# A change to a kernel

A Trainium2 kernel in Tile. Each change is traced through the code before it is run; then its result is given, and at the end why.

## The inputs

From the reference program:

~~~python
D_MODEL = 1024
BATCH = 1
SEQ = 256
DEPTH = 2
CTX_LEN = 256
GRID_W = 64
N_EVEN = (DEPTH + 1) // 2
N_ODD = DEPTH // 2
ALPHA = (2.0 * DEPTH) ** 0.25
BETA = (8.0 * DEPTH) ** -0.25
N_MOD = 9
D_FF = 2816
LN_EPS = 1e-6
D_FOURIER = D_MODEL // 2
FOURIER_GROUPS = 8
D_HYENA = D_MODEL // 2
HY_ORDER = 2
HY_SHORT = 3
HY_EMB = 33
HY_HID = 64
HY_FAST_DECAY = 0.3
HY_SLOW_DECAY = 1.5
HY_TARGET = 1e-2
EV_IN = D_FOURIER + (HY_ORDER + 1) * D_HYENA
CHUNK = 64
GLA_HEADS = 4
GLA_DK = D_MODEL // 16
GLA_DV = D_MODEL // 8
GLA_RANK = 16
GLA_TAU = 16.0
D_GLA = GLA_HEADS * GLA_DV
HG_HEADS = 4
HG_D = 128
D_HG = HG_HEADS * HG_D
OD_SIZES = (GLA_HEADS * GLA_DK, GLA_HEADS * GLA_DK, D_GLA, D_GLA, GLA_RANK, GLA_RANK,
            D_HG, D_HG, D_HG, D_HG, D_HG)
OD_IN = sum(OD_SIZES)
kernel_name = 'hybrid_fourier_hyena_gla_hgrn2_prefix_dit'
_drawn_inputs = setup_inputs
def setup_inputs(seed: int = 0) -> dict:
    key = jax.random.key(seed)
    ks = iter(jax.random.split(key, 28))
    D = D_MODEL
    def nrm(shape, scale):
        return jax.random.normal(next(ks), shape, jnp.float32) * scale
    return {
        'x': nrm((BATCH, SEQ, D), 1.0),
        'c': nrm((BATCH, D), 1.0),
        'ctx': nrm((BATCH, CTX_LEN, D), 1.0),
        'c_ctx': nrm((D,), 1.0),
        'mod_w': nrm((DEPTH, D, N_MOD * D), D ** -0.5),
        'mod_b': nrm((DEPTH, N_MOD * D), 0.02),
        'ffn_w_in': nrm((DEPTH, 2, D, 2 * D_FF), D ** -0.5),
        'ffn_w_out': nrm((DEPTH, 2, D_FF, D), D_FF ** -0.5 * BETA),
        'ln_g': 1.0 + nrm((DEPTH, 3, D), 0.02),
        'ln_b': nrm((DEPTH, 3, D), 0.02),
        'ev_w_in': nrm((N_EVEN, D, EV_IN), D ** -0.5),
        'ev_w_out': nrm((N_EVEN, D_FOURIER + D_HYENA, D), (D_FOURIER + D_HYENA) ** -0.5 * BETA),
        'hy_conv_w': nrm((N_EVEN, HY_SHORT, 3 * D_HYENA), HY_SHORT ** -0.5),
        'hy_conv_b': nrm((N_EVEN, 3 * D_HYENA), 0.02),
        'hy_w1': nrm((N_EVEN, HY_EMB, HY_HID), HY_EMB ** -0.5),
        'hy_b1': nrm((N_EVEN, HY_HID), 0.02),
        'hy_w2': nrm((N_EVEN, HY_HID, HY_HID), HY_HID ** -0.5),
        'hy_b2': nrm((N_EVEN, HY_HID), 0.02),
        'hy_w3': nrm((N_EVEN, HY_HID, 2 * HY_ORDER * D_HYENA), HY_HID ** -0.5),
        'hy_freq': 1.0 + nrm((N_EVEN, HY_HID), 0.02),
        'hy_skip': nrm((N_EVEN, HY_ORDER, D_HYENA), 1.0),
        'od_w_in': nrm((N_ODD, D, OD_IN), D ** -0.5),
        'od_w_out': nrm((N_ODD, D_GLA + D_HG, D), (D_GLA + D_HG) ** -0.5 * BETA),
        'gla_a_up': nrm((N_ODD, 2, GLA_RANK, GLA_HEADS * GLA_DK), GLA_RANK ** -0.5),
        'gla_a_b': nrm((N_ODD, 2, GLA_HEADS * GLA_DK), 0.02),
        'gla_norm_g': 1.0 + nrm((N_ODD, GLA_DV), 0.02),
        'hg_lb': nrm((DEPTH, D_HG), 0.1),
        'hg_norm_g': 1.0 + nrm((N_ODD, HG_D), 0.02),
    }
def setup_inputs(seed=0):
    import zlib
    import numpy as np
    out = dict(_drawn_inputs(seed))
    spreads = {}
    factors = {'ctx': 2.955,
     'hy_conv_b': 6.292,
     'hy_b1': 8.0,
     'hy_b2': 8.0,
     'hy_freq': 8.0,
     'gla_a_b': 8.0,
     'gla_norm_g': 8.0,
     'hg_lb': 5.137,
     'hg_norm_g': 8.0}
    for name, (base, spread) in spreads.items():
        noise = np.random.default_rng([zlib.crc32(name.encode()), seed]).standard_normal(out[name].shape)
        drawn = base * np.exp(spread * noise) if base else spread * noise
        out[name] = jnp.asarray(drawn.astype(out[name].dtype))
    for name, factor in factors.items():
        out[name] = (out[name] * factor).astype(out[name].dtype)
    return out
~~~

## The kernel

This version passes the check below. Parts that the changes do not touch are left out, as marked.

~~~python
from contextlib import ExitStack
import numpy as np
import concourse.bass as bass
import concourse.tile as tile
from concourse import mybir
from concourse._compat import with_exitstack
F32 = mybir.dt.float32
F32R = mybir.dt.float32r
BF16 = mybir.dt.bfloat16
I32 = mybir.dt.int32
AF = mybir.ActivationFunctionType
ALU = mybir.AluOpType
PSUM = bass.MemoryType.PSUM
DRAM = bass.MemoryType.DRAM
P = 128
D = 1024
KD = D // P
L = 256
# ... lines 19 to 22 left out
ALPHA = 4.0 ** 0.25
EPS = 1e-6
# ... lines 25 to 30 left out
GATE_ROW = {(0, 2): 0, (0, 5): 1, (0, 8): 2, (1, 2): 3, (1, 5): 4, (1, 8): 5}
COL_OF = {0: 0, 1: 1, 3: 2, 4: 3, 6: 4, 7: 5}
class Stream:
    def __init__(self, nc, pool, tag, bufs, spare, ahead_load, ahead_split):
        self.nc, self.pool, self.tag, self.bufs, self.spare = nc, pool, tag, bufs, spare
        self.units = []
        self.raw, self.split = {}, {}
        self.n_load = self.n_split = self.pos = 0
        self.ahead_load, self.ahead_split = ahead_load, ahead_split
    def add(self, src, split=True, spare=False, pool=False):
# ... lines 41 to 52 left out
    def split_to(self, i):
        while self.n_split <= min(i, len(self.units) - 1):
            j = self.n_split
            self.load_to(j + self.ahead_load)
            src, split, spare, pool = self.units[j]
            if split:
                w = self.raw.pop(j)
                if spare:
                    hi, lo = self.spare([P, 1024], F32R, "hi"), self.spare([P, 1024], F32R, "lo")
                else:
                    hi = self.pool.tile([P, 1024], F32R, tag="whi", name=f"whi{j}")
                    lo = self.pool.tile([P, 1024], F32R, tag="wlo", name=f"wlo{j}")
                self.nc.scalar.copy(hi, w)
                self.nc.vector.tensor_tensor(lo, w, hi.bitcast(F32), op=ALU.subtract)
                self.split[j] = (hi, lo)
            self.n_split += 1
    def split_spare(self, i):
        while self.n_split <= i and self.n_split < len(self.units) and self.units[self.n_split][2]:
            self.split_to(self.n_split)
    def get(self, limit=1 << 30):
        i = self.pos
        self.split_to(max(i, min(i + self.ahead_split, limit - 1)))
        self.load_to(self.n_split - 1 + self.ahead_load)
        self.pos += 1
        return self.split.pop(i) if self.units[i][1] else self.raw.pop(i)
# ... lines 78 to 80 left out
def g_(n, d):
    SEEN[n] = G0.get(n, d)
    return G.get(n, G0.get(n, d))
FL0 = {'tl00': 0, 'tl30': 1, 'tl10': 1, 'c0': 1, 'xT31': 0, 'tl21': 0, 'xT01': 0, 'tl20': 0, 'w3': 1, 'te11': 0, 'fl10': 1, 'w0': 1, 'xT20': 0, 'te01': 1, 'te10': 0, 'xT21': 0, 'te21': 1, 'fl00': 0, 'xT11': 0, 'te20': 1, 'te31': 1, 'w1': 1, 'tl01': 0, 'xT10': 0, 'c1': 0, 's20': 1, 'tl11': 1, 's21': 0, 'te30': 0, 'xT00': 0, 'fl01': 1, 'tl31': 1, 'fl11': 1, 'xT30': 0, 'ab1': 0, 'w2': 1, 'ab0': 1}
class Flags:
    def get(self, n, d):
        return g_("F" + n, int(FL0.get(n, d)))
# ... lines 88 to 96 left out
def kernel_body(ctx: ExitStack, tc: tile.TileContext, a, out, stop=None):
# ... lines 98 to 100 left out
    wp = ctx.enter_context(tc.tile_pool(name="wp", bufs=3))
    sp = ctx.enter_context(tc.tile_pool(name="sp", bufs=31))
    hp = ctx.enter_context(tc.tile_pool(name="hp", bufs=1))
    tp = ctx.enter_context(tc.tile_pool(name="tp", bufs=4))
    ps = ctx.enter_context(tc.tile_pool(name="ps", bufs=8, space=PSUM))
# ... lines 106 to 108 left out
    def S(shape, dt=F32, name="s"):
        count[0] += 1
        return sp.tile(shape, dt, tag="s", name=f"{name}{count[0]}")
    def H(shape, dt=F32, name="h"):
        count[0] += 1
        return tp.tile(shape, dt, tag="h", name=f"{name}{count[0]}", bufs=5)
# ... lines 115 to 117 left out
    def PS(name="ps"):
        count[0] += 1
        return ps.tile([P, 512], F32, tag="ps", name=f"{name}{count[0]}")
    ws = Stream(nc, wp, "raw", 3, S, 2, 2)
    ms = Stream(nc, wp, "mraw", None, S, 2, 0)
    bg = []
    def step(n=1):
        for _ in range(n):
            while bg:
                try:
                    next(bg[0])
                    break
                except StopIteration:
                    bg.pop(0)
    def flush():
        while bg:
            step()
    def run(*gens):
        for g in gens:
            for _ in g:
                pass
    def run_some(g, n):
        for _ in range(n):
            next(g, None)
    def chain(*gens):
        for g in gens:
            yield from g
    def zipped(*gens):
        gens = list(gens)
        while gens:
            for g in list(gens):
                try:
                    next(g)
                except StopIteration:
                    gens.remove(g)
            yield
# ... lines 154 to 173 left out
    def split(dst_hi, dst_lo, src, lo_eng=None):
        act.copy(dst_hi, src)
        (lo_eng or dve).tensor_tensor(dst_lo, src, dst_hi.bitcast(F32), op=ALU.subtract)
# ... lines 177 to 197 left out
    gates = []
# ... lines 199 to 220 left out
    hT = {}
# ... lines 222 to 225 left out
    def load_ln(ln, l, n, gate, streams=2):
        ln.append(bcast(a["ln_g"][l, n:n + 1, :], "lng"))
        yield
        ln.append(bcast(a["ln_b"][l, n:n + 1, :], "lnb"))
        ln.append([])
        for s in range(streams):
            yield
            ln[2].append(bcast(gate_d[gate, s:s + 1, :], "gate"))
        yield
# ... lines 235 to 304 left out
    key = ["s"]
# ... lines 306 to 327 left out
    def new_hT():
        t = hp.tile([P, KD, 2, T], F32R, tag="hT", name=f"hT{count[0]}")
        for k in range(KD):
            hT[k] = t[:, k]
        hT["all"] = t
    def transposed(g, xn):
        pt = PS("ptr")
# ... lines 335 to 337 left out
    def to_hT(t, g, xn, l, m, pt=None, eng=None):
        s = t // 2
        if pt is None:
            pt = transposed(g, xn)
# ... lines 342 to 358 left out
    def close(t, y, gate, g, b, ax, eps, nxt, late=False, fine=False):
        yield from post_ln(t, y, gate, g, b, ax, eps, fine)
        if nxt is None:
            return
        xn = {}
        yield from norm(t, xn)
        if "all" not in hT:
            new_hT()
        tr = zipped(to_hT(t, 0, xn[t], *nxt), to_hT(t, 1, xn[t], *nxt))
        if late:
            pend[t] = tr
        else:
            yield from tr
# ... lines 372 to 374 left out
    def mm3(o, wh, wl, xh, xl, start, stop):
        pe.matmul(o, lhsT=wh, rhs=xh, start=start, stop=False)
        pe.matmul(o, lhsT=wh, rhs=xl, start=False, stop=False)
        pe.matmul(o, lhsT=wl, rhs=xh, start=False, stop=stop)
# ... lines 379 to 383 left out
    def tok_mm(y, w, lhs, k, t, nk):
        hh, hl = lhs(k, t)
# ... lines 386 to 388 left out
    def tok_out(lhs, nk, tiles, fill=None, tail=0, done=None, cuts=None, hmajor=False):
# ... lines 390 to 393 left out
        def mm(t, w, k, i):
            hh, hl = lhs(k, t)
            c = cols[t][i]
            mm3(y[t][i], hh, hl, w[0][:, c], w[1][:, c], k == 0, k == nk - 1)
# ... lines 398 to 406 left out
        held = {}
        last = ws.pos + tail
        limit = last
# ... lines 410 to 442 left out
    def tm_head(tiles, done, n=1):
        w = {}
        todo = None
        limit = ws.pos + 4 * n
        k0 = key[0]
# ... lines 448 to 484 left out
        for _ in range(n):
            pe.matmul(wm[:, 0:P], lhsT=ones, rhs=ones, start=True, stop=True)
    def to_features(dst, pairs, h):
        yield
        pt = PS("pt")
# ... lines 490 to 497 left out
        for kp in range(4):
# ... lines 499 to 505 left out
    def ffn(l, i, extra=(), head=None):
# ... lines 507 to 514 left out
        for f in range(2, KF):
            if f % 2 == 0:
                for s in range(2):
                    hs[s][f // 2] = S([P, 2, 2, L], F32R, name="hh")
            if f == 5 and stop == "head":
                return hs
            pa, pu = PS("pa"), PS("pu")
            fm_unit(pa)
            if todo:
                run(todo)
                todo = None
            step(1)
            fm_unit(pu)
            step(1 + f % 2)
            sa = H([P, T], name="sa")
            act.activation(sa, pa, AF.Silu)
            dve.tensor_tensor(sa, sa, pu, op=ALU.mult)
            for s in range(2):
                h = hs[s][f // 2][:, f % 2]
                split(h[:, 0], h[:, 1], sa[:, L * s:L * s + L], gp)
        return hs
    def ffn_close(l, i, hs, nxt):
        ln = []
        loads = load_ln(ln, l, 2 * i, GATE_ROW[l, 8 if i else 2])
        def lhs(k, t):
            h = hs[t // 2][k // 2][:, k % 2]
            c = slice(P * (t % 2), P * (t % 2) + P)
            return h[:, 0, c], h[:, 1, c]
        def fill(k):
            if k % 2:
                hs[0].pop(k // 2)
                step(1)
            if k in range(10, 18, 2):
                next(loads)
        def closing(t, y, late=False):
            g, b, gates = ln
            return close(t, y, gates[t // 2], g, b, 2 * ALPHA, 4 * EPS, nxt, late, not late)
        y = tok_out(lhs, KF, (0, 1), fill)
        flush()
        hT.clear()
        k0 = key[0] = f"c{l}{i}"
        bg.append(alternate(closing(0, y[0]), closing(1, y[1])))
        def done(t, y):
            if t == 3:
                hs.clear()
            ws.split_spare(ws.pos + g_(f"{k0}a{t}", 2 * t - 3))
            if t == 3:
                flush()
            bg.append(closing(t, y, True))
            now.append(t)
        def fill(k):
            if now:
                step(g_(f"{k0}s3", 1))
            elif k >= KF - TAIL:
                step(g_(f"{k0}s2", 1))
            else:
                if k % 2:
                    hs[1].pop(k // 2)
                if k >= KF - TAIL - 3:
                    ws.split_spare(ws.pos + g_(f"{k0}b{KF - TAIL - k}", 1))
                step(g_(f"{k0}s1", 2) if k > g_(f"{k0}s0", 2) else 1)
# ... lines 576 to 578 left out
    def load_consts(src, name):
        _, m, _, n = src.shape
# ... lines 581 to 587 left out
        split(t[:, :, 0], t[:, :, 1], r)
        yield t
    def sin_layer(dst, pin, bias, freq):
        v = H([dst.shape[0], L], name="sv")
        dve.tensor_scalar(v, pin, bias, freq, op0=ALU.add, op1=ALU.mult)
        n = H([dst.shape[0], L], name="sn")
# ... lines 594 to 621 left out
    def filter_hidden(zt, w1, w2, hd, hc):
        for i, w, x, n in ((0, w1, zt, 64), (1, w2, hd[0:64, 0], P)):
            p1 = PS("p1")
            pe.matmul(p1[0:n, 0:L], lhsT=w, rhs=x, start=True, stop=True)
            yield from sin_layer(hd[0:n, i], p1[0:n, 0:L], hc[0:n, i:i + 1], hc[0:n, 2:3])
    def spectrum(o, hd, w3, win, cs, skip, T=None):
        early, T = T is not None, T or S
        sd, ab, s2 = [], [], []
        def lin(tt):
            pf = [PS("pf") for _ in range(2)]
            for dr in range(2):
                r = slice(64 * dr, 64 * dr + 64)
                pe.matmul(pf[dr], lhsT=hd[r, 1, tt:L:2], rhs=w3[r, o], start=True, stop=True)
            return pf
        def norm1():
            pn = PS("pn")
# ... lines 638 to 641 left out
            ab.clear()
            return pn
        def product(c, e):
            pk = PS("pk")
            mm3(pk, cs[:, c, 0, e], cs[:, c, 1, e], sd[e][0][:, c], sd[e][1][:, c], True, True)
            return pk
        def scale():
            pr = PS("pr")
            for j in range(4):
                pe.matmul(pr[:, P * j:P * j + P], lhsT=eb[:, j], rhs=rc, start=True, stop=True)
            rs = H([P, 512], name="rs")
# ... lines 653 to 656 left out
        if early:
            lins.append(lin(1))
            yield
        for tt in range(2):
            if tt == len(lins):
                lins.append(lin(tt))
                yield
            fb = T([P, 2, 512], name="fb")
            for dr in range(2):
                dve.tensor_tensor(fb[:, dr], lins[tt][dr], win[:, tt], op=ALU.mult)
            if tt == 0:
                gp.memset(fb[0:1, 1], 0.0)
            yield
            s2.append(T([P, 2, 512], name="s2"))
            ab.append(T([P, 2, 512], name="ab"))
            (gp if not early or FL.get(f"s2{tt}", 1) else dve).tensor_tensor(s2[tt][:, 1], fb[:, 0], fb[:, 1], op=ALU.subtract)
            dve.tensor_tensor(s2[tt][:, 0], fb[:, 0], fb[:, 1], op=ALU.add)
            if early and FL.get(f"ab{tt}", 1):
                dve.scalar_tensor_tensor(ab[tt], fb, -1.0, fb, op0=ALU.mult, op1=ALU.max)
            else:
                act.activation(ab[tt], fb, AF.Abs)
            yield
            if early and tt:
                pn = norm1()
                yield
            sd.append((S([P, 2, 512], F32R, name="fhi"), S([P, 2, 512], F32R, name="flo")))
            for c in range(2):
                split(sd[tt][0][:, c], sd[tt][1][:, c], s2[tt][:, c], (gp if FL.get(f"fl{tt}{c}", c) else dve) if early else (gp if c else dve))
            yield
        if not early:
            yield
            pn = norm1()
            yield
        rc = H([P, P], name="rc")
        dve.tensor_scalar_add(rc, pn[:, 0:P], 1e-6)
        dve.reciprocal(rc, rc)
        eb = H([P, 4, P], name="eb")
# ... lines 694 to 702 left out
        else:
            for _ in range(3):
# ... lines 705 to 707 left out
        for c, e in todo:
            pk = pks.pop((c, e), None) or product(c, e)
# ... lines 710 to 714 left out
            else:
# ... lines 716 to 718 left out
                else:
                    yield from combine(o, c, kk)
            yield
    def combine(o, c, kk):
        d = H([P, 512], name="kd")
# ... lines 724 to 729 left out
    def combine_first():
        for c in range(2):
# ... lines 732 to 735 left out
            yield from combine(0, c, kk)
    def queue_even():
        for kp in range(4):
            ws.add(a["ev_tm"][kp], True, True, g_(f"qeh{kp}", kp % 2))
        for f in range(12):
            ws.add(a["ev_in"][f], True, False, g_(f"qei{f}", 0))
        for k in range(KD):
            ws.add(a["ev_out"][P * k:P * k + P, :], True, k < 5, g_(f"qeo{k}", 0))
    def even_mixer():
# ... lines 745 to 747 left out
        at = {}
        def done_a(t, y):
            at[t] = S([P, 2, 512], F32R, name="at")
            split(at[t][:, 0], at[t][:, 1], y)
        tm_head(range(NT), done_a)
        def conv(g):
            for i in range(4):
                if i % 2 == 0:
                    pair = S([P, 2, T], name="cv")
                pu = PS("pu")
# ... lines 758 to 764 left out
                cv[g].append(pair[:, i % 2])
# ... lines 766 to 769 left out
        def tok_major(g):
            for t in range(NT):
                pt = PS("pt")
                c = L * (t // 2) + t % 2
                for f in range(4):
                    pe.transpose(pt[:, P * f:P * f + P], cv[g][f][:, c:c + L - 1:2], ident)
                if g == 0:
                    if t % 2 == 0:
                        z[t // 2] = S([P, 2, 512], name="z")
                    act.copy(z[t // 2][:, t % 2], pt)
                else:
# ... lines 781 to 783 left out
                    if g_(f"ex{g}{t}", 0):
                        dve.tensor_copy(x[t // 2][:, t % 2], pt)
                    else:
                        act.copy(x[t // 2][:, t % 2], pt)
                if t == NT - 1:
                    cv[g].clear()
# ... lines 790 to 796 left out
        def forward(o, s):
            zc = []
            for c in range(2):
                pz = [PS("pz"), PS("pz")]
# ... lines 801 to 809 left out
                zc.append(t)
# ... lines 811 to 825 left out
            for n, (yy, op) in enumerate(((y0, ALU.add), (zc, ALU.subtract), (y0, ALU.subtract), (zc, ALU.add))):
                if n % 2 == 0:
                    ys[o, s].append(S([P, 2, 512], name="yf"))
                dve.tensor_tensor(ys[o, s][n // 2][:, n % 2], yy[:, 0], yy[:, 1], op=op)
                yield
        def inverse(o, s):
            for e in range(2):
                po = PS("po")
                for c in range(2):
                    pe.matmul(po, lhsT=con["idft"][:, c, e], rhs=ys[o, s][e][:, c], start=c == 0, stop=c == 1)
                yield
                x = xg[o][s][:, e]
                if o:
                    if e == 0:
                        z2[s] = S([P, 2, 512], name="z2")
                    dve.tensor_tensor(z2[s][:, e], po, x, op=ALU.mult)
                else:
                    if e == 0:
                        z[s] = S([P, 2, 512], name="z")
                    dve.tensor_tensor(z[s][:, e], po, x, op=ALU.mult)
                if e:
                    ys.pop((o, s))
                yield
        pq, yr = {}, []
        def over_tokens(s):
            for f in range(4):
                if f not in pq:
                    pq[f] = S([P, 2, 2, L], F32R, name="pq")
                pp = PS("pp")[:, 0:L]
                for tt in range(2):
                    w, m = at[2 * s + tt][:, :, P * f:P * f + P], con["four_t"]
                    mm3(pp, w[:, 0], w[:, 1], m[:, 0, 0, tt], m[:, 0, 1, tt], tt == 0, tt == 1)
                split(pq[f][:, 0, s], pq[f][:, 1, s], pp)
                if f == 3:
                    at.pop(2 * s), at.pop(2 * s + 1)
                yield
        def over_channels():
            M = 129
            for f in range(4):
                if f % 2 == 0:
                    yr.append(S([P, 2, T], name="yr"))
                pa = PS("py")[:, 0:2 * M + 2].rearrange("p (s t) -> p s t", s=2)
                pb = PS("py")[:, 0:2 * P].rearrange("p (s t) -> p s t", s=2)
                q, m = pq.pop(f), con["four_f"]
                mm3(pa, m[:, 0, 0, 0], m[:, 0, 1, 0], q[:, 0, :, 0:M + 1], q[:, 1, :, 0:M + 1], True, True)
                mm3(pb, m[:, 0, 0, 1], m[:, 0, 1, 1], q[:, 0, :, P:], q[:, 1, :, P:], True, True)
# ... lines 872 to 877 left out
        def fourier():
            for f in range(4):
                split(hT[f][:, 0], hT[f][:, 1], yr[f // 2][:, f % 2])
                yield
        def to_yt(s):
            for g in range(2):
                pt = PS("pt")
                for f in range(2):
                    for e in range(2):
                        pe.transpose(pt[:, 256 * f + P * e:256 * f + P * e + P],
                                     z2[s][:, e, P * (2 * g + f):P * (2 * g + f) + P], ident)
                yield
                y = hT["all"][:, 4 + 2 * g:6 + 2 * g, :, L * s:L * s + L]
                y = y.rearrange("p k c (i e) -> p k c e i", e=2)
                split(y[:, :, 0], y[:, :, 1], pt.rearrange("p (f e i) -> p f e i", f=2, e=2))
                yield
        def renew():
            hT.clear()
            new_hT()
# ... lines 897 to 899 left out
        for i in range(2):
            gens[f"l{i}"], gens[f"o{i}"], gens[f"t{i}"] = load_k(i), over_tokens(i), to_yt(i)
            for s in range(2):
                gens[f"f{i}{s}"], gens[f"i{i}{s}"] = forward(i, s), inverse(i, s)
        for i, (n, g) in enumerate(consts.items()):
# ... lines 905 to 913 left out
        before, after = EVEN.split("|")
        run(go(before.split()))
        return go(after.split())
# ... lines 917 to 937 left out
    def queue_odd():
        for f in range(17):
            ws.add(a["od_fm"][f], f != 6, f < g_("SPN", 4), g_(f"qoi{f}", int(f in (1, 3, 4) or f > 5 and f % 2 == 1)))
        for n in range(4):
            for kp in range(4):
                ws.add(a["od_tm"][n, kp], True, n == 3, g_(f"qot{n}{kp}", kp % 2))
        for k in range(KD):
            ws.add(a["od_out"][P * k:P * k + P, :], True, k < 5, g_(f"qoo{k}", int(k < 5)))
    def odd_mixer():
        ab_c = Q([P, 2, 2], name="abc")
        sy.dma_start(out=ab_c, in_=a["gla_a_b"])
        aup = H([P, 2, 256], name="aup")
        sy.dma_start(out=aup, in_=a["gla_up"])
        reset = []
        for d in range(2):
            t = S([P, 2 * T], name="reset")
            sy.dma_start(out=t, in_=a["scan_reset"][d:d + 1, :].to_broadcast([P, 2 * T]))
            reset.append(t)
        masks = H([P, 2, P], I32, name="masks")
# ... lines 957 to 965 left out
        V = [{}, {}]
        def fm_lat(n):
            o = PS("ql")[:, 0:L]
            w = ws.get()
            for m, (a_, b_) in enumerate(((0, 0), (1, 0), (0, 1))):
                for k in range(KD):
                    pe.matmul(o, lhsT=w[a_][:, P * k:P * k + P], rhs=hT[k][:, b_, 0:L], start=m + k == 0, stop=m == 2 and k == KD - 1)
            step(n)
            return o
        qs = S([P, 4, L], name="qh")
        for i in range(4):
            o = fm_lat(g_(f"o{i}", 2))
            act.copy(scan_view(qs[:, i]), raster(o))
            if i == g_("od2", 0):
                due(2)
            if i == g_("of", 3):
                flush()
# ... lines 983 to 989 left out
        for i in range(2):
            z = S([P, 2, 512], name="az")
            gp.memset(z, 0.0)
            az.append(z)
        pab = PS("pab")
        w = ws.get()
        for n in range(2):
            for k in range(KD):
                j = k % 4
                pe.matmul(pab[32 * j:32 * j + 32, :], lhsT=w[:, P * k:P * k + 32], rhs=hT[k][:, n, :].bitcast(F32),
                          start=n == 0 and k < 4, stop=n == 1 and k >= 4, tile_position=(0, 32 * j))
        ab = H([P, T], name="ab")
        act.copy(ab, pab)
        E, U = [], []
        def gla_exp():
            for d in range(2):
                xb = S([P, 2, T], name="xb")
                for f in range(2):
                    pg = PS("pg")
# ... lines 1009 to 1014 left out
                E.append(xb)
                yield
            for d in range(2):
# ... lines 1018 to 1022 left out
                U.append(u)
# ... lines 1024 to 1026 left out
            E.clear()
# ... lines 1028 to 1049 left out
        bg.extend([lower_bound(), gla_exp()])
        for d in range(2):
            for i in range(4):
                j = 1 + i // 2
                pf = PS("pf")
                fm_unit(pf)
                step(g_(f"of{d}{i}", 2))
# ... lines 1057 to 1064 left out
        flush()
        bg.extend([zipped(log_scan(0, j), log_scan(1, j)) for j in (1, 2)])
        bg.append(zipped(*[chain(gla_log(d), log_scan(d, 0)) for d in range(2)]))
        kg = S([P, 2, T], name="kg")
        K[0][0] = K[1][0] = kg
        for i in range(2):
            pk = PS("pk")
            fm_unit(pk)
            step(g_(f"ok{i}", 3))
# ... lines 1074 to 1121 left out
        def states(d, j):
            tb = 0 if d == 0 else 1
            kc, dt, v = KC[d, j], DT[d, j], V[min(j, 1)]
            pt, pb = PS("pt"), PS("pb")
            for f in range(2):
                for tt in range(2):
                    pe.transpose(pt[:, 256 * f + P * tt:256 * f + P * tt + P], kc[:, f, P * tt:P * tt + P], ident)
                pe.transpose(pb[:, P * f:P * f + P], kc[:, f, L:], ident)
            kT = S([P, 6, P], name="kT")
            act.copy(kT[:, 0:4], pt.rearrange("p (n c) -> p n c", n=4))
            act.copy(kT[:, 4:6], pb[:, 0:256].rearrange("p (n c) -> p n c", n=2))
            yield
            yield
            yield
            pu = PS("pu")
            for f in range(2):
                for n in range(2 if j == 0 else 1):
                    r = slice(64 * n, 64 * n + 64) if j == 0 else slice(0, P)
                    hd = 2 * f + n if j == 0 else 2 * (j - 1) + f
                    vc = slice(P * hd, P * hd + P)
                    for tt in range(2):
                        pe.matmul(pu[r, P * f:P * f + P], lhsT=kT[:, 2 * f + tt, r], rhs=v[2 + tt][:, vc], start=tt == 0, stop=tt == 1)
                    pe.matmul(pu[r, 256 + P * f:256 + P * f + P], lhsT=kT[:, 4 + f, r], rhs=v[tb][:, vc], start=True, stop=True)
            st = S([P, 2, 2, P], name="st")
            act.copy(st[:, 0].rearrange("p f v -> p (f v)"), pu[:, 0:256])
            yield
            for f in range(2):
                dve.scalar_tensor_tensor(st[:, 1, f], st[:, 0, f], dt[:, f], pu[:, 256 + P * f:256 + P * f + P], op0=ALU.mult, op1=ALU.add)
# ... lines 1150 to 1159 stand in the diff
                qk, xx = QK[d, j], XX[d, j]
                kk = (qk if c == d else xx)[r, 1, f, P * tt:P * tt + P]
                pe.matmul(pa[d][n // 2][:, P * (n % 2) + 64 * c:P * (n % 2) + 64 * c + 64], lhsT=kk,
                          rhs=qk[r, 0, f, P * tt + 64 * c:P * tt + 64 * c + 64], start=True, stop=True)
            if j:
                yield
            z = az[turn[0] % 2]
            turn[0] += 1
            for d in range(2):
                for h in range(nh // 2):
# ... lines 1170 to 1180 stand in the diff
                    pe.matmul(oc, lhsT=am[:, P * n:P * n + P], rhs=v[tt][:, P * hd:P * hd + P], start=True, stop=False)
                for d in range(2):
                    s = 0 if (d == 0) == (tt == 0) else 1
                    for oc, n, r, hd in pair:
                        pe.matmul(oc, lhsT=XX[d, j][r, 0, f, P * tt:P * tt + P], rhs=ST[d, j][r, s, f, :],
                                  start=False, stop=d == 1)
            if j == 0:
                for h in range(2):
                    act.copy(OG[:, tt].rearrange("p (f h v) -> p h f v", f=2, h=2)[:, h],
                             po[h][:, 0:256].rearrange("p (f v) -> p f v", f=2))
            else:
                act.copy(OH[:, tt, 256 * (j - 1):256 * j], po[0][:, 0:256])
            if tt:
# ... lines 1194 to 1199 stand in the diff
                w = ws.get()
                for t in tiles:
                    tm_mm(y[t], w, kp, t)
                    step(n)
            return y
        def permute(dst, src):
            for r in range(4):
                for w in range(2):
                    p0 = 64 * (r % 2) + 32 * w
                    sy.dma_start(out=dst[r:P:4, w, :], in_=src[p0:p0 + 32, r // 2, :])
        bg.extend([zipped(operands(0, j), operands(1, j)) for j in (1, 2)])
        y = tm_group(range(NT), 1)
        vl, vc, vp = (S([P, 2, 512], name="v") for _ in range(3))
# ... lines 1213 to 1215 left out
        for t in range(2):
            act.copy(vc[:, t], y[2 + t])
            V[1][t], V[1][2 + t] = vp[:, t], vc[:, t]
        OG = S([P, 2, 512], name="OG")
        OH = S([P, 2, 512], name="OH")
        bg.append(zipped(operands(0, 0), operands(1, 0)))
        for j in (1, 2):
            bg.append(zipped(states(0, j), states(1, j)))
            bg.extend([attend(j, tt) for tt in range(2)])
        y = tm_group(range(NT), 1)
        gl_, gc_ = (S([P, 2, 512], name="vg") for _ in range(2))
        for t in range(2):
            act.copy(gl_[:, t], y[t])
            act.copy(gc_[:, t], y[2 + t])
            V[0][t], V[0][2 + t] = gl_[:, t], gc_[:, t]
        gn = H([P, 2, P], name="gn")
        for n, g in enumerate(("gla_norm_g", "hg_norm_g")):
            gp.dma_start(out=gn[:, n], in_=a[g].to_broadcast([P, P]))
        def norm_heads(o, tt, gain):
            sq = H([P, 512], name="sq")
            act.activation(sq, o[:, tt], AF.Square)
            yield
            ss = Q([P, 4], name="ss")
            dve.tensor_reduce(ss, sq.rearrange("p (h v) -> p h v", h=4), axis=mybir.AxisListType.X, op=ALU.add)
            r = Q([P, 4], name="rr")
            rpow(r, ss, EPS, 1.0 / P)
            yield
            for h in range(4):
                c = slice(P * h, P * h + P)
                dve.scalar_tensor_tensor(o[:, tt, c], o[:, tt, c], r[:, h:h + 1], gain(h), op0=ALU.mult, op1=ALU.mult)
            yield
# ... lines 1247 to 1254 stand in the diff
            act.copy(gg[:, t], y[t])
        gq = S([P, 2, 512], name="gp")
        permute(gq, gg)
        def hg_gate(tt):
            act.activation(gq[:, tt], gq[:, tt], AF.Tanh, scale=0.5)
            yield
            dve.tensor_scalar(gq[:, tt], gq[:, tt], 0.5, 0.5, op0=ALU.mult, op1=ALU.add)
            dve.tensor_tensor(OH[:, tt], OH[:, tt], gq[:, tt], op=ALU.mult)
            yield
        rest = list(bg)
# ... lines 1265 to 1283 stand in the diff
            for f in range(2):
                pt = PS("pt")
                for tt in range(2):
                    pe.transpose(pt[:, P * tt:P * tt + P], o[:, tt, P * (k + f):P * (k + f) + P], ident)
                yh, yl = hT[k + f][:, 0, 0:L], hT[k + f][:, 1, 0:L]
                act.copy(raster(yh), scan_view(pt[:, 0:L]))
                dve.tensor_tensor(raster(yl), scan_view(pt[:, 0:L]), raster(yh).bitcast(F32), op=ALU.subtract)
                yield
        def og_yt(t):
            pt = PS("pt")
            for f in range(4):
                pe.transpose(pt[:, P * f:P * f + P], OG[:, t, P * f:P * f + P], ident)
# ... lines 1296 to 1304 stand in the diff
                ws.add(a["ffn_tm"][c, kp], True, c < 2, g_(f"qlh{c}{kp}", kp % 2 if c < 2 else 0) if c < 6 else 0)
        for k in range(KF):
            ws.add(a["ffn_out"][l, i, P * k:P * k + P, :], True, KF - TAIL <= k < KF - 1)
    def ffn_lat(l, i):
        hs = {}
        def chunk():
            y = [PS("ya"), PS("yb")]
            for kp in range(4):
                w = ws.get()
                for t in range(2):
                    tm_mm(y[t], w, kp, t)
                step(1)
            return y
        def gated(c, t, pa, pu, n):
            if t == 0:
                for f in range(0, n, 2):
                    hs[2 * c + f // 2] = S([P, 2, 2, L], F32R, name="hl")
            h = H([P, 512], name="ht")
            act.activation(h[:, 0:P * n], pa, AF.Silu)
            dve.tensor_tensor(h[:, 0:P * n], h[:, 0:P * n], pu, op=ALU.mult)
            return to_features(slice(P * t, P * t + P), [hs[2 * c + f] for f in range(n // 2)], h)
        bg.append(tm_head((0, 1), lambda t, pa, pu: gated(0, t, pa, pu, 4), 2))
        bg.append(mods([(1, 8)]))
        for c in range(1, 5):
            pa = chunk()
            pu = chunk()
            bg[0:0] = [gated(c, t, pa[t], pu[t], 4) for t in range(2)]
        p = chunk()
        bg[0:0] = [gated(5, t, p[t][:, 0:256], p[t][:, 256:512], 2) for t in range(2)]
        flush()
# ... lines 1335 to 1337 left out
        ln = []
        run(load_ln(ln, l, 2 * i, GATE_ROW[l, 8], 1))
        g, b, gates = ln
        def final(t, y):
            key[0] = "z"
            if t == 0:
                yield from post_ln(t, y, gates[0], g, b, 2 * ALPHA, 4 * EPS, True)
# ... lines 1345 to 1347 left out
            st = H([P, 4, 6], name="st")
            c0 = 0
            for p in y:
                c = slice(c0, c0 + p.shape[-1])
                dve.tensor_tensor(z[:, c], p, gates[0][:, c], op=ALU.mult)
                yield
                dve.scalar_tensor_tensor(z[:, c], X[t][:, c], 2 * ALPHA, z[:, c], op0=ALU.mult, op1=ALU.add)
# ... lines 1355 to 1362 left out
            rpow(rstd, mv[:, 1:2], 4 * EPS)
            yield
            for h in range(2):
                c = slice(512 * h, 512 * h + 512)
                dve.scalar_tensor_tensor(z[:, c], z[:, c], mv[:, 0:1], g[:, c], op0=ALU.subtract, op1=ALU.mult)
            yield
            for h in range(2):
                c = slice(512 * h, 512 * h + 512)
                dve.scalar_tensor_tensor(x1[:, c], z[:, c], rstd, b[:, c], op0=ALU.mult, op1=ALU.add)
                (act if h else sy).dma_start(out=out[0, P * t:P * t + P, c], in_=x1[:, c])
                yield
        def done(t, y):
            f = final(t, y)
            if t:
                for _ in range(3):
                    next(f)
            bg.append(f)
# ... lines 1380 to 1385 stand in the diff
        g, b, gates = ln
# ... lines 1387 to 1400 stand in the diff
            bg.append(close(t, y, gates[t // 2], g, b, ALPHA, EPS, nxt, True))
# ... lines 1402 to 1413 stand in the diff
            o = H([P, T], name="o")
            dve.tensor_tensor(o, hT[k][:, 0].bitcast(F32), hT[k][:, 1].bitcast(F32), op=ALU.add)
            sy.dma_start(out=out[k], in_=o)
    def dump_X():
        for t in range(NT):
            sy.dma_start(out=out[t], in_=X[t])
    sy.dma_start(out=cc, in_=a["c_cols"])
    gp.memset(cst, 0.0)
    dve.memset(mhalf, -0.5)
    dve.memset(ones, 1.0)
    act.activation(cst[:, :, 0:2], cc, AF.Silu)
    queue_ffn(0, 0)
# ... lines 1426 to 1437 left out
    def prepare(t):
        st = {}
        yield from norm(t, st)
        xT[t] = S([P, D], name="xT")
        for g in range(2):
            c = slice(512 * g, 512 * g + 512)
            if FL.get(f"xT{t}{g}", t < 2):
# ... lines 1445 to 1448 left out
    def first_mods():
        for h in range(2):
            for m in range(2):
                pm = PS("pm")
                for k in range(KD):
                    if k % 2 == 0:
                        w = ms.get().rearrange("p (k c) -> p k c", k=2)
                    for j in range(4):
                        pe.matmul(pm[32 * j:32 * j + 32, 0:P], lhsT=cst[:, k, :], rhs=w[:, k % 2, P * j:P * j + P],
                                  start=k == 0, stop=k == KD - 1, tile_position=(0, 32 * j))
                    if k % 2:
                        yield
                rr = H([P, P], name="modr")
                act.copy(rr, pm[:, 0:P])
                yield
                pt = PS("pt")
                pe.matmul(pt[:, 0:8], lhsT=rr, rhs=sel.rearrange("p s j -> p (s j)"), start=True, stop=True)
                dve.scalar_tensor_tensor(modc[:, 0, COL_OF[m], :, 4 * h:4 * h + 4], pt[:, 0:8].rearrange("p (s j) -> p s j", s=2),
# ... lines 1467 to 1473 left out
    first = first_mods()
# ... lines 1475 to 1477 left out
        return wp.tile(shape, F32, tag=tag, name=f"{name}{count[0]}")
# ... lines 1479 to 1482 left out
    ms.ahead_load = ws.ahead_load = 0
# ... lines 1484 to 1486 left out
    def split_cs():
        for i in range(2):
            split(cs[:, i, 0], cs[:, i, 1], con["dft"][:, i], gp if FL.get(f"c{i}", 1) else dve)
            yield
    def split_w():
        for i in range(6):
            ws.split_to(i)
            yield
    wm = PS("wm")
    def warm():
        while True:
            for _ in range(4):
# ... lines 1499 to 1512 left out
    def spec():
        yield from spectrum(0, hd, con["w3"], con["win"], cs, lambda: con["skip"], W)
    gens = {"h": filter_hidden(*hid), "f": spec(), "m": first_mods(), "c": split_cs(),
            "w": split_w(), "W": warm(), "F": loads(), "M": load_ahead(ms, 16), "R": load_ahead(ws, 6), "X": load_xs()}
    new_hT()
    def first_hT(t, g):
        yield from to_hT(t, g, None, 0, 0, xT[t][:, 512 * g:512 * g + 512], (FL.get(f"te{t}{g}", t == 0 or (t + g) % 2), FL.get(f"tl{t}{g}", t > 0 and (t + g) % 2)))
# ... lines 1520 to 1526 left out
    order = ORDER.split()
    go(order[:order.index("x")])
    def head(tiles, done):
        y = {}
        def units():
            for g in range(2):
                w = [ws.get(ws.pos + 1) for _ in range(2)]
                for t in tiles:
                    if g == 0:
                        y[t] = PS("hd")
# ... lines 1537 to 1541 left out
        gens["x"] = units()
        go(order[order.index("x"):])
        run(gens["f"], gens["x"], gens["w"])
        xT.clear()
        ms.ahead_load = ws.ahead_load = 2
        return gens["d3"]
    if stop == "hT":
        flush()
# ... lines 1550 to 1552 left out
    hs = ffn(0, 0, [zipped(chain(spectrum(1, hd, con["w3"], con["win"], cs, lambda: con["skip"]), combine_first()), mods([(0, m) for m in range(2, 8)]))], head)
# ... lines 1554 to 1556 left out
    if stop == "ffn0":
        flush()
        return dump_X()
    bg.append(even_mixer())
    if stop == "even":
        flush()
        return dump_hT()
    mixer_close(0, (0, 1, 2, 3), (0, 6))
    if stop == "evx":
        flush()
        return dump_X()
    hs = ffn(0, 1, [mods([(0, 8)] + [(1, m) for m in range(4)])])
    ffn_close(0, 1, hs, (1, 0))
    if stop == "l0":
        flush()
        return dump_X()
    hs = ffn(1, 0, [mods([(1, m) for m in range(4, 8)])])
    ffn_close(1, 0, hs, (1, 3))
# ... lines 1575 to 1582 stand in the diff
            sy.dma_start(out=out[t], in_=X[t])
        return
    ffn_lat(1, 1)
def lay_out(inputs):
    f32 = np.float32
    i = {k: np.asarray(v) for k, v in inputs.items()}
    o = {}
    o["x"] = np.concatenate([i["x"][0], i["ctx"][0]], 0)
    o["c_cols"] = np.stack([i["c"][0], i["c_ctx"]], -1).reshape(8, P, 2).transpose(1, 0, 2)
    o["mod_w0"] = i["mod_w"][0][:, 0:2 * D]
    o["mod_w"] = i["mod_w"].reshape(2, D, 9, KD, P).transpose(0, 2, 3, 4, 1)
    o["c_rows"] = np.stack([i["c"][0], i["c_ctx"]])
    o["mod_bias"] = np.broadcast_to(i["mod_b"].reshape(2, 9, 1, 8, P), (2, 9, 2, 8, P)).transpose(4, 0, 1, 2, 3)
# ... lines 1596 to 1602 left out
    o["ffn_in"] = i["ffn_w_in"].reshape(2, 2, KD, P, 2, KF, P).transpose(0, 1, 5, 4, 3, 2, 6).reshape(2, 2, KF, 2, P, 1024)
# ... lines 1604 to 1606 left out
    o["ev_in"] = i["ev_w_in"][0][:, 512:].reshape(KD, P, 12, P).transpose(2, 1, 0, 3).reshape(12, P, 1024)
# ... lines 1608 to 1617 left out
    for n, c in enumerate(("hy_b1", "hy_b2", "hy_freq")):
# ... lines 1619 to 1630 left out
    for g in range(2):
        c = slice(64 * g, 64 * g + 64)
# ... lines 1633 to 1639 left out
    o["od_fm"] = np.stack([od[:, c:c + P].reshape(KD, P, P).transpose(1, 0, 2).reshape(P, 1024) for c in cols])
# ... lines 1641 to 1648 left out
    parts.append(np.concatenate([w[:, 2560:FF], w[:, FF + 2560:]], 1))
# ... lines 1650 to 1669 left out
def kernel(**inputs):
    import concourse.bacc as _bacc
    from concourse.bass_utils import run_bass_kernel_spmd as _run
# ... lines 1673 to 1677 left out
~~~

## The check

Each version is built for the chip and then run in the instruction-level simulator with its race detector on. The run must end, and the outputs must be finite and agree with the reference within bounds. A version can fail by a data race, a semaphore race, a deadlock, NaN or inf, wrong values, a read of memory that it has not written, or a refusal by the build. The simulator fills memory that was never written with NaN and refuses most reads of bytes that still belong to an earlier tile. Tile gives a tile its slot at its first write; tiles of one tag take their slots in the order in which the code first writes them, while other ready work may be reordered; a deadlock over slots is found when the kernel is built.

## Change 1, to the kernel above

~~~diff
--- before.py
+++ after.py
@@ -1150,10 +1150,12 @@
             ST[d, j] = st
             KC[d, j] = None
             yield
-        def attend(j, tt):
-            v = V[min(j, 1)]
-            lst = [(2 * h + f, f, slice(64 * h, 64 * h + 64), 2 * f + h) for h in range(2) for f in range(2)] if j == 0 else \
+        AM = {}
+        def heads(j):
+            return [(2 * h + f, f, slice(64 * h, 64 * h + 64), 2 * f + h) for h in range(2) for f in range(2)] if j == 0 else \
                 [(f, f, slice(0, P), 2 * (j - 1) + f) for f in range(2)]
+        def scores(j, tt):
+            lst = heads(j)
             nh = len(lst)
             pa = [[PS("pF") for _ in range(nh // 2)] for _ in range(2)]
             for d, c, (n, f, r, hd) in [(d, c, p) for f in range(2) for d in range(2) for c in (d, 1 - d) for p in lst if p[1] == f]:
@@ -1170,11 +1172,12 @@
                     dve.copy_predicated(z[:, d, 256 * h:256 * h + 256].rearrange("p (n i) -> p n i", i=P),
                                         masks[:, d:d + 1, :].to_broadcast([P, 2, P]),
                                         pa[d][h][:, 0:256].rearrange("p (n i) -> p n i", i=P))
-            am = H([P, 512], name="am")
+            am = AM[j, tt] = H([P, 512], name="am")
             dve.tensor_tensor(am[:, 0:P * nh], z[:, 0, 0:P * nh], z[:, 1, 0:P * nh], op=ALU.add)
             yield
-            yield
-            po = [PS("po") for _ in range(nh // 2)]
+        def outputs(j, tt):
+            v, am, lst = V[min(j, 1)], AM.pop((j, tt)), heads(j)
+            po = [PS("po") for _ in range(len(lst) // 2)]
             for f in range(2):
                 pair = [(po[n // 2][:, P * (n % 2):P * (n % 2) + P], n, r, hd) for n, g, r, hd in lst if g == f]
                 for oc, n, r, hd in pair:
@@ -1194,6 +1197,10 @@
                 for d in range(2):
                     QK[d, j] = XX[d, j] = ST[d, j] = None
             yield
+        def attend(j, tt):
+            yield from scores(j, tt)
+            yield
+            yield from outputs(j, tt)
         def tm_group(tiles, n):
             y = {t: PS("tm") for t in tiles}
             for kp in range(4):
@@ -1247,8 +1254,7 @@
         rg = S([P, 2, 512], name="rg")
         def norm_og(t):
             return norm_heads(OG, t, lambda h: rg[:, t, P * h:P * h + P])
-        bg.append(zipped(states(0, 0), states(1, 0)))
-        bg.extend([attend(0, 0), zipped(attend(0, 1), norm_og(0))])
+        bg.extend([scores(0, 0), zipped(states(0, 0), states(1, 0)), scores(0, 1), outputs(0, 0)])
         y = tm_group(range(2), 2)
         gg = S([P, 2, 512], name="gg")
         for t in range(2):
@@ -1265,19 +1271,20 @@
         bg.clear()
         bg.append(zipped(chain(*rest), chain(zipped(*[chain(hg_gate(t), norm_heads(OH, t, lambda h: gn[:, 1])) for t in range(2)]))))
         w = {}
-        for t in range(2):
+        def readout(t, n):
             y = PS("rc")
             for kp in range(4):
                 if kp not in w:
-                    w[kp] = ws.get()
+                    w[kp] = ws.get(ws.pos + 4 - kp)
                 tm_mm(y, w[kp], kp, t)
-                step(2)
-                if t == 1 and kp == 0:
-                    ws.split_to(ws.pos + g_("AHEAD", 5))
+                step(n)
             act.activation(rg[:, t], y, AF.Silu)
             dve.tensor_tensor(rg[:, t].rearrange("p (h v) -> p h v", h=4), rg[:, t].rearrange("p (h v) -> p h v", h=4),
                               gn[:, 0:1].to_broadcast([P, 4, P]), op=ALU.mult)
-        w.clear()
+        readout(0, 4)
+        ws.split_to(ws.pos + 2)
+        flush()
+        old = dict(hT)
         hT.clear()
         new_hT()
         def to_yt(k, o):
@@ -1296,9 +1303,17 @@
             y = hT["all"][:, 4:8, :, P * t:P * t + P]
             split(y[:, :, 0], y[:, :, 1], pt.rearrange("p (f t) -> p f t", f=4))
             yield
-        flush()
-        run(to_yt(0, OH), to_yt(2, OH), og_yt(0))
-        return chain(norm_og(1), iter([None] * g_("PAUSE", 9)), og_yt(1))
+        new = dict(hT)
+        run(norm_og(0), to_yt(0, OH), to_yt(2, OH), og_yt(0))
+        def rest():
+            for t in (old, new):
+                hT.clear()
+                hT.update(t)
+                if t is old:
+                    readout(1, 1)
+            old.clear()
+            w.clear()
+        return outputs(0, 1), rest, chain(norm_og(1), iter([None] * 3)), og_yt(1)
     def queue_ffn_lat(l, i):
         for c in range(11):
             for kp in range(4):
@@ -1380,6 +1395,44 @@
         tok_out(lhs, KF, (0, 1), lambda k: step(2 if k < KF - TAIL else 1), TAIL, done,
                 [slice(0, 512), slice(512, 768), slice(768, 1024)])
         flush()
+    def close_latents(out1, rest, norm1, yt1, nxt):
+        ln = []
+        run(load_ln(ln, 1, 1, GATE_ROW[1, 5], 1))
+        g, b, gates = ln
+        first = ws.pos
+        limit = first + KD
+        while limit < len(ws.units) and ws.units[limit][2]:
+            limit += 1
+        w, y = {}, {t: [PS("y"), PS("y")] for t in range(2)}
+        def mm(t, k, h):
+            hh, hl = hT[k][:, 0, P * t:P * t + P], hT[k][:, 1, P * t:P * t + P]
+            c = slice(512 * h, 512 * h + 512)
+            mm3(y[t][h], hh, hl, w[k][0][:, c], w[k][1][:, c], k == 0, k == KD - 1)
+        bg.append(out1)
+        for k in range(KD):
+            w[k] = ws.get(limit)
+            for h in range(2):
+                mm(0, k, h)
+            step(1)
+            ws.split_to(first + (4, 5, 6, 7, 7, 8, 9, 9)[k])
+        flush()
+        key[0] = "m1"
+        bg.append(close(0, y[0], gates[0], g, b, ALPHA, EPS, nxt, True))
+        rest()
+        run(norm1)
+        for i, (h, k) in enumerate([(h, k) for h in range(2) for k in range(4)]):
+            mm(1, k, h)
+            if i % 2:
+                step(1)
+                ws.split_to(first + 10 + i // 2)
+        run(yt1)
+        for i, (h, k) in enumerate([(h, k) for h in range(2) for k in range(4, 8)]):
+            mm(1, k, h)
+            if i % 2:
+                step(1)
+        flush()
+        bg.append(close(1, y[1], gates[0], g, b, ALPHA, EPS, nxt, True))
+        step(1)
     def mixer_close(l, tiles, nxt):
         ln = []
         run(load_ln(ln, l, 1, GATE_ROW[l, 5], tiles[-1] // 2 + 1))
@@ -1387,14 +1440,11 @@
         def lhs(k, t):
             return hT[k][:, 0, P * t:P * t + P], hT[k][:, 1, P * t:P * t + P]
         def done(t, y):
-            seen["y"] = t
             if t == tiles[-1]:
-                if not l:
-                    ws.split_spare(ws.pos + g_(f"{k0}a", 3))
+                ws.split_spare(ws.pos + g_(f"{k0}a", 3))
                 flush()
-            elif not l:
+            else:
                 ws.split_spare(ws.pos + g_(f"{k0}A{t}", 0))
-            if t != tiles[-1]:
                 older.append(t - 1)
             if t == tiles[0]:
                 key[0] = k0
@@ -1402,12 +1452,9 @@
         k0 = f"m{l}"
         def fill(k):
             step(g_(f"{k0}s", 2))
-            if l and "y" not in seen:
-                ws.split_to(first + (4, 5, 7, 8, 9, 10, 11, 11)[k])
             if k == g_(f"{k0}k", 5) and older:
                 due(older.pop())
-        older, seen = [], {}
-        first = ws.pos
+        older = []
         tok_out(lhs, KD, tiles, fill, KD, done, None, g_(f"{k0}h", 0))
     def dump_hT():
         for k in range(KD):
@@ -1575,8 +1622,7 @@
     if stop == "ffn1":
         flush()
         return dump_X()
-    bg.append(odd_mixer())
-    mixer_close(1, (0, 1), (1, 6))
+    close_latents(*odd_mixer(), (1, 6))
     if stop == "odx":
         flush()
         for t in range(2):
~~~

### Trace

1. Diff, in order.
- `attend` is split into `scores` (PSUM `pF`, scratch `az`, tag-`h` tile `am`, kept in the dict `AM`) and `outputs` (PSUM `po`, writes `OG`/`OH`, drops `QK/XX/ST` at `tt == 1`). `attend` chains the two.
- The queue for j = 0 becomes `scores(0, 0)`, both `states`, `scores(0, 1)`, `outputs(0, 0)`. `outputs(0, 1)` is returned.
- The readout loop becomes `readout(t, n)`. Only `readout(0, 4)` runs before `new_hT()`. The old views are kept in `old`.
- After `norm_og(0)`, `to_yt(0)`, `to_yt(2)` and `og_yt(0)` run on the new `hT`. `rest()` swaps `old` back, runs `readout(1, 1)`, then restores `new`.
- `close_latents` is new: PSUM `y` (four banks), eight held weight pairs `w[k]`, prefetch through `split_to`.
- `mixer_close` loses its latent special cases, and the caller uses `close_latents`.

2. Order of the split attention. Does `outputs(0, 0)` read its `ST` and `V` after they are written? `states` sets `ST[d, j] = st` in the second queue item, and `outputs(0, 0)` is the fourth. `V[0]` is filled from the group before `bg.extend`. `AM[j, tt]` is set in `scores` before its last `yield`, and `outputs` pops it in its body, which runs on the first `next`. For `outputs(0, 1)` the generator object is only created at the return; its pop happens in `close_latents` at `step(1)` after k = 0, when `AM[0, 1]` exists. `QK/XX/ST` are cleared at `tt == 1` only, so `scores(0, 1)` and `outputs(0, 0)` still see them. These name lookups hold.

3. The name `rest`. `rest = list(bg)` is used in `chain(*rest)`, whose arguments are unpacked at once, before `def rest()` rebinds the local. The returned object is therefore the function, and no generator picks up the wrong value.

4. `norm_og(0)`. It reads `rg[:, 0]`, written by `readout(0, 4)`, and `OG[:, 0]`, written by `outputs(0, 0)`, which is consumed by the queue and `flush()`. `norm1` and `yt1` touch token tile 1; `rg[:, 1]` is written in `rest()` and `OG[:, 1]` by `out1`, flushed before. The order of values in the program text is sound.

5. The two `hT` tiles. `new_hT` reads `hp.tile([P, KD, 2, T], F32R, tag="hT", ...)`, without a `bufs` argument, and the pool is `tc.tile_pool(name="hp", bufs=1)`. So tag `hT` has one slot. In this diff the old tile keeps a reader (`readout(1, 1)` through `tm_mm`, swapped in by `hT.update(t)` with `t is old`), traced after the first writes of the new tile. Those first writes are in `to_yt(0, OH)`: `act.copy(raster(yh), scan_view(pt[:, 0:L]))` with `yh` a view of `hT[k + f]`. Question: can the scheduler release the old tile in time?

6. The release of the old tile depends on all its accessors, so the new tile gets its slot only after the matmuls of `readout(1)` have run. Those matmuls come later in the text. `readout(1)` needs its weights `w[kp]`, already fetched and split by `readout(0)`, and a bank for `y = PS("rc")`.

7. Can `rc` of `readout(1)` get its bank before the new `hT` is written? All PSUM tiles are tag `ps`, eight slots, first written in code order. Between `new_hT()` and that `rc` the code first-writes:
- two `pt` in `to_yt(0)`, two in `to_yt(2)`, one in `og_yt(0)`: transposes of `OH` and `OG`, able to run, but each bank is freed only after its copy into the new `hT`;
- `y[0][0]` and `y[0][1]` in `close_latents`, by `mm(0, 0, 0)` and `mm(0, 0, 1)`;
- two `po` in `outputs(0, 1)`, at `step(1)` after k = 0.
Only after all of these does `rest()` run.

8. First trip of the loop: k = 0, h = 0. `hh, hl = hT[0][:, 0, 0:128], hT[0][:, 1, 0:128]` are views of the new tile, since `hT` was last set by `new_hT()`. `mm3(y[0][0], hh, hl, ...)` is the first write of `y[0][0]`, with `start=True`, and reads the new `hT`. It therefore needs the copies of `to_yt(0, OH)`, which need the `hT` slot.

9. Middle and last trips: k = 4 and k = 7 read `hT[4]` and `hT[7]`, written by `og_yt(0)`, also into the new tile. All eight trips precede `flush()`, and `rest()` comes after that flush.

10. The circle: first write of new `hT` → waits for release of old `hT` → waits for the `readout(1)` matmuls → waits for the `rc` bank, first written after `y[0][0]` → waits for `mm(0, 0, 0)` → waits for data in new `hT`. Free banks do not break it, because the order of first writes within `ps` is fixed. Even by count, five `pt`, two `y[0]` and two `po` make nine tiles before `rc` for eight banks, with the five `pt` stuck.

11. Did the code before have this second live tile? There, both trips of `for t in range(2)` finished their `tm_mm` reads before `hT.clear()` and `new_hT()`, so the old tile had no reader after the new one's first write. Around `ffn_close`, the reads of `hT` are in `ffn`, before `hT.clear()`; `close` writes into an existing tile when `"all"` is present. One slot was enough at those places.

12. Remaining places. In `close_latents` eight pairs `w[k]` are held: `queue_odd` marks `k < 5` spare, so those use tag `s`, and k = 5, 6, 7 take the three `whi`/`wlo` slots exactly, with the next units spare. The total demand on the 31 `s` slots cannot be formed, since several allocating lines are left out. The matmuls put F32R operands into PSUM banks of 512 columns, half a row each, which is legal by the Trainium skill's PSUM page (one output within one bank).

13. Weighing. Names, value order and operands hold. The single slot of tag `hT` is needed by two tiles at once, and the reader of the older one lies behind, in PSUM order, a writer that needs the newer one. That cycle exists on every schedule. The forecast is a deadlock over slots, found while the kernel is built.

Verdict before the run: it deadlocks (chance of passing: 4 in 100).

### Result

The version deadlocked.

~~~text
DeadlockException: Deadlock detected!
Tile hT1553_12274 (needed by I-12290, InstTensorCopy from kernel.py::1296) is waiting for a slot of tag 'hT' of pool 'hp' (bufs=1); all of that tag's slots are held by hT1297_10398.
Tile raw327_12352 (needed by I-12353, InstDMACopy from kernel.py::50) is waiting for a slot of tag 'raw' of pool 'wp' (bufs=3); all of that tag's slots are held by raw324_12262, raw325_12268, raw326_12346.
If the tiles on a line above must be live at the same time, raise bufs= for their tag or give some of them another tag.
  line 1721, in kernel: build(nc, arrays, (1, L, D))
  line 1714, in build: with tile.TileContext(nc) as tc:
~~~

## Trying a fix

Step 10's circle: hT1553, first written by I-12290 at line 1296, needs the slot of hT1297, still read by `readout(1, 1)`. The raw327 line likely follows from that stall. The context columns of hT1297 have no later reader, so the repair puts the mixer output there.

~~~diff
--- before.py
+++ after.py
@@ -1285,7 +1285,4 @@
         ws.split_to(ws.pos + 2)
         flush()
-        old = dict(hT)
-        hT.clear()
-        new_hT()
         def to_yt(k, o):
             for f in range(2):
@@ -1293,5 +1290,5 @@
                 for tt in range(2):
                     pe.transpose(pt[:, P * tt:P * tt + P], o[:, tt, P * (k + f):P * (k + f) + P], ident)
-                yh, yl = hT[k + f][:, 0, 0:L], hT[k + f][:, 1, 0:L]
+                yh, yl = hT[k + f][:, 0, L:2 * L], hT[k + f][:, 1, L:2 * L]
                 act.copy(raster(yh), scan_view(pt[:, 0:L]))
                 dve.tensor_tensor(raster(yl), scan_view(pt[:, 0:L]), raster(yh).bitcast(F32), op=ALU.subtract)
@@ -1301,16 +1298,10 @@
             for f in range(4):
                 pe.transpose(pt[:, P * f:P * f + P], OG[:, t, P * f:P * f + P], ident)
-            y = hT["all"][:, 4:8, :, P * t:P * t + P]
+            y = hT["all"][:, 4:8, :, L + P * t:L + P * t + P]
             split(y[:, :, 0], y[:, :, 1], pt.rearrange("p (f t) -> p f t", f=4))
             yield
-        new = dict(hT)
         run(norm_og(0), to_yt(0, OH), to_yt(2, OH), og_yt(0))
         def rest():
-            for t in (old, new):
-                hT.clear()
-                hT.update(t)
-                if t is old:
-                    readout(1, 1)
-            old.clear()
+            readout(1, 1)
             w.clear()
         return outputs(0, 1), rest, chain(norm_og(1), iter([None] * 3)), og_yt(1)
@@ -1406,5 +1397,6 @@
         w, y = {}, {t: [PS("y"), PS("y")] for t in range(2)}
         def mm(t, k, h):
-            hh, hl = hT[k][:, 0, P * t:P * t + P], hT[k][:, 1, P * t:P * t + P]
+            q = slice(L + P * t, L + P * t + P)
+            hh, hl = hT[k][:, 0, q], hT[k][:, 1, q]
             c = slice(512 * h, 512 * h + 512)
             mm3(y[t][h], hh, hl, w[k][0][:, c], w[k][1][:, c], k == 0, k == KD - 1)
~~~

No second hT tile is allocated, so that slot wait cannot occur. Output columns 256 to 511 are disjoint from readout columns 128 to 255, and the later `close` writes only columns 0 to 255. No space is added. The risk left is the demand on the 31 `s` slots, with eight held by the readout weights and ten by `od_out`, which left-out lines keep from being settled; a count over printed lines fits. Chance of passing: 77 in 100.

The patched version passed the check.

The run confirms that the patched version builds without the slot cycle and gives right values; it was not run on a chip. The patch cures the fault and keeps the deferred readout, giving up only the separate tile for the mixer output. That the context columns have no later reader, and the column ranges given for the readout and for `close`, rest on left-out lines and were guesses. No other place to mend shows in the printed code.

## Why change 1 failed

`hp` has `bufs=1` and `new_hT` gives tag `hT` no count of its own, so a successor tile gets its slot only when every accessor of the earlier tile is done. Slots within `ps` are given in the order of first writes, and that order put the deferred reader's bank behind a writer that needed the successor. Before the change both readouts were written ahead of `new_hT()`, so no reader of the old tile lay behind the new one.

On a chip. The build stops while the instructions are being ordered, so no program exists and nothing reaches a chip.

The trace in hindsight. Steps 5 to 10 decided it. The result settles the slot question of step 5, since it names the two `hT` tiles, but not the bank link of step 10, which stays an inference. Step 5 takes the `hT` read inside `tm_mm` from left-out lines; the swap in `rest()` supports it. Step 12 leaves the `s` total open; the patched version adds no tile to that tag and builds, so the demand fits there. The trace did not foresee the `raw` line of the message. No second fault showed once the cycle was gone.

To carry over. When a change defers a read of a tile past the first write of its successor under the same tag, compare the tag's `bufs` with the tiles live together, then check whether the deferred reader comes behind work that needs the successor, for example by data, by a slot of any tag given in first-write order, such as its PSUM bank here, or by a fixed order on its engine.
